# A change to a kernel

A Trainium2 kernel in raw Bass for eight cores. Each change is traced through the code before it is run; then its result is given, and at the end why.

## The inputs

From the reference program:

~~~python
D_MODEL = 1024
BATCH = 8
SEQ = 2048
DEPTH = 1
DEC_BATCH = 16
DEC_SEQ = 16
PAST_LEN = 4096
CHUNK = 64
WINDOW = 128
WIN_CHUNKS = WINDOW // CHUNK
N_HEADS = 16
N_KV_HEADS = 4
HEAD_DIM = 64
GROUP_REP = N_HEADS // N_KV_HEADS
ATTN_WIDTH = N_HEADS * HEAD_DIM
KV_WIDTH = N_KV_HEADS * HEAD_DIM
POOL_WINDOWS = (2, 4, 8, 16)
N_POOL_GROUPS = len(POOL_WINDOWS)
POOL_WIDTH = D_MODEL
POOL_GROUP = POOL_WIDTH // N_POOL_GROUPS
POOL_HIST = max(POOL_WINDOWS) - 1
N_BUCKETS = 32
MAX_DISTANCE = 128
EPS = 1e-6
NEG_INF = -1e30
SPLIT_SIZES = (ATTN_WIDTH, KV_WIDTH, KV_WIDTH, ATTN_WIDTH, POOL_WIDTH, POOL_WIDTH, D_MODEL, D_MODEL)
IN_WIDTH = sum(SPLIT_SIZES)
def setup_inputs(seed: int = 0) -> dict:
    key = jax.random.key(seed)
    ks = jax.random.split(key, 16)
    def nrm(k, shape, scale):
        return jax.random.normal(k, shape, jnp.float32) * scale
    return {
        "x_prompt": nrm(ks[0], (BATCH, SEQ, D_MODEL), 1.0),
        "x_sample": nrm(ks[1], (DEC_BATCH, DEC_SEQ, D_MODEL), 1.0),
        "state_attn_k": nrm(ks[2], (DEPTH, DEC_BATCH, WINDOW, N_KV_HEADS, HEAD_DIM), 1.0),
        "state_attn_v": nrm(ks[3], (DEPTH, DEC_BATCH, WINDOW, N_KV_HEADS, HEAD_DIM), 1.0),
        "state_pool": nrm(ks[4], (DEPTH, DEC_BATCH, POOL_HIST, POOL_WIDTH), 1.0),
        "norm_gain": 1.0 + nrm(ks[5], (DEPTH, D_MODEL), 0.1),
        "w_in": nrm(ks[6], (DEPTH, D_MODEL, IN_WIDTH), D_MODEL ** -0.5),
        "q_norm_gain": 1.0 + nrm(ks[7], (DEPTH, HEAD_DIM), 0.1),
        "k_norm_gain": 1.0 + nrm(ks[8], (DEPTH, HEAD_DIM), 0.1),
        "attn_sinks": nrm(ks[9], (DEPTH, N_HEADS), 1.0),
        "rel_bias": nrm(ks[10], (N_BUCKETS, N_HEADS), 0.5),
        "pool_w": nrm(ks[11], (DEPTH, N_POOL_GROUPS, POOL_GROUP, POOL_GROUP), POOL_GROUP ** -0.5),
        "pool_scale": 1.0 + nrm(ks[12], (DEPTH, POOL_WIDTH), 0.1),
        "w_attn_br": nrm(ks[13], (DEPTH, ATTN_WIDTH, D_MODEL), ATTN_WIDTH ** -0.5),
        "w_pool_br": nrm(ks[14], (DEPTH, POOL_WIDTH, D_MODEL), POOL_WIDTH ** -0.5),
        "w_out": nrm(ks[15], (DEPTH, D_MODEL, D_MODEL), D_MODEL ** -0.5),
    }
~~~

## The kernel

This version passes the check below. Parts that the changes do not touch are left out, as marked.

~~~python
from contextlib import ExitStack
import math
import numpy as np
import concourse.bass as bass
import concourse.mybir as mybir
from concourse.bass_utils import run_bass_kernel_spmd
F32 = mybir.dt.float32
BF16 = mybir.dt.bfloat16
ALU = mybir.AluOpType
AF = mybir.ActivationFunctionType
NCORES = 8
SEQ = 2048
D = 1024
NT = SEQ // 128
NTOK = SEQ + 32
NCH = 5
CH = NTOK // NCH
EPS = 1e-6
RING = 8
XS = 8
GORDER = (3, 2, 1, 0)
NG_GATES = 3
EARLY = 2
EARLY_TILES = (EARLY * CH + 127) // 128
NEW_TILES = [[t for t in range(NT + 1) if (c * CH + 127) // 128 <= t < (c * CH + CH + 127) // 128] for c in range(NCH)]
STORED = [(typ, i) for typ, n in (("k", 2), ("v", 2), ("q", 8), ("ag", 8), ("pu", 8), ("pg", 8), ("ma", 8), ("mp", 8),
                                  ("wa", 8), ("wp", 8), ("wo", 8), ("pw", 2)) for i in range(n)]
NBLK = len(STORED)
def cols(c):
    return slice(c * CH, (c + 1) * CH)
def tile_cols(t):
    return slice(t * 128, min((t + 1) * 128, NTOK))
class Banks:
    def __init__(self):
        self.n = [0] * 8
        self.i = 0
    def rot(self, lo, n):
        self.i += 1
        return self.use(lo + self.i % n)
    def use(self, b):
        self.n[b] += 1
        return (b, self.n[b])
def plan():
    bk = Banks()
    out = []
    def step(kind, *a, banks=(), blocks=()):
        out.append((kind, a, list(banks), list(blocks)))
    waiting = []
    nt = [0]
    def unit(typ, i, c):
        step("qa", typ, i, c, banks=[bk.rot(0, 5)], blocks=[(typ, i, 0)])
        flush()
        waiting.append((typ, i, c))
    def flush():
        while waiting:
            step("qb", *waiting.pop(), banks=[bk.use(5)])
    def turn():
        nt[0] += 1
        return bk.use(6 + nt[0] % 2)
    def xb(t):
        step("xb", t, banks=[turn()])
    def values(t):
        for sq in range(1 if t < NT else 2):
            step("v", t, sq, banks=[turn()], blocks=[("v", 0, 0), ("v", 1, 0)])
# ... lines 65 to 73 left out
        nxt = NEW_TILES[c + 1] if c + 1 < NCH else []
        old = NEW_TILES[c][3:] if c == 0 else NEW_TILES[c]
        for n, (typ, i) in enumerate([("k", 0), ("k", 1), ("q", 0), ("q", 1), ("q", 2), ("q", 3)]):
            unit(typ, i, c)
            for t in nxt[n:n + 1]:
                step("xa", t)
            for t in old[n:n + 1]:
                values(t)
            if n >= 2:
                for t in nxt[n - 2:n - 1]:
                    xb(t)
        if c == 0:
            step("setup", banks=[bk.use(5)])
    step("toeplitz")
    for i in range(4, 8):
        for c in range(NCH):
            unit("q", i, c)
    flush()
    def gate(typ, i, c):
        step("gate", typ, i, c, banks=[bk.rot(0, 8)], blocks=[(typ, i, 0)])
    for i in range(8):
        for c in range(NCH):
            gate("pg", i, c)
    def pool_parts(lo, n):
        its = [(lo + k, GORDER[(lo + k) // NCH], (lo + k) % NCH) for k in range(n)]
        for k in range(n + 2):
            if k < n:
                for j in range(2):
                    yield "pu", its[k] + (j,)
            if 0 < k <= n:
                yield "mix", its[k - 1]
            if k < n:
                yield "pre", its[k]
            if k > 1:
                yield "pool", its[k - 2]
    def pool_step(kind, a, banks):
        if kind == "pu":
            it, g, c, j = a
            step("pu", it, g, j, c, banks=[banks()], blocks=[("pu", 2 * g + j, 0)])
        elif kind == "pool":
            step("pool", *a, banks=[banks(), banks()])
        else:
            step(kind, *a)
        return kind in ("pu", "pool")
# ... lines 118 to 120 left out
    for kind, a in pool_parts(0, NG_GATES * NCH):
# ... lines 122 to 131 left out
    n_first = 2 * EARLY_TILES
    def dense_bank():
        return bk.rot(4, 4)
    def early_parts():
        for jb in range(8):
            for c in range(EARLY):
                for w in range(2):
                    yield "gm1", (jb, c, w)
            for c in range(EARLY):
                if c == 1:
                    yield "th", (jb,)
                for w in range(2):
                    if jb:
                        yield "br1", (jb - 1, c, w)
        for c in range(EARLY):
            for w in range(2):
                yield "br1", (7, c, w)
        for jb in range(8):
            for c in range(EARLY):
                yield "fin", (c, jb)
    def early_step(kind, a):
        if kind == "gm1":
            step("gm1", *a, banks=[dense_bank()], blocks=[(("ma", "mp")[a[2]], a[0], 0)])
        elif kind == "br1":
            step("br1", *a, banks=[dense_bank()], blocks=[(("wa", "wp")[a[2]], a[0], 0)])
        elif kind == "fin":
            step("fin", *a, banks=[dense_bank()], blocks=[("wo", a[1], 0)])
        else:
            step(kind, *a)
        return kind != "th"
    first = list(pool_parts(NG_GATES * NCH, (4 - NG_GATES) * NCH))
    later = list(early_parts())
    n_one, n_two = sum(k in ("pu", "pool") for k, a in first), sum(k != "th" for k, a in later)
    taken = [0]
    def fill(upto, parts, do):
        while parts and (taken[0] < upto or parts[0][0] == "th"):
            taken[0] += do(*parts.pop(0))
    pair = [(0, bk.n[0]), (1, bk.n[1])]
    def scores(item, kt):
        t = item[0]
        if t == 0 and kt == 0:
            return
        step("sc", *item, kt, banks=pair)
    def fill_at(x):
        if x <= 2 * n_first:
            fill(n_one * x / (2 * n_first), first, lambda k, a: pool_step(k, a, dense_bank))
        else:
            fill(n_one + (n_two - 4) * (x - 2 * n_first) / (2 * (len(items) - n_first)), later, early_step)
    scores(items[0], 0)
    scores(items[0], 1)
    for n, item in enumerate(items):
        if n == n_first:
            fill(n_one + 1, first, lambda k, a: pool_step(k, a, dense_bank))
            step("early")
            taken[0] = n_one
        if n + 1 < len(items):
            scores(items[n + 1], 0)
        fill_at(2 * n + 1)
        if n + 1 < len(items):
            scores(items[n + 1], 1)
        od = [bk.use(2), bk.use(3)]
        step("pv", *item, banks=od)
        step("norm", *item, banks=od)
        fill_at(2 * n + 2)
    fill(n_one + n_two + 1, later, early_step)
    step("residual")
    def merge(jb, c):
        step("gm", jb, c, banks=[bk.rot(0, 8), bk.rot(0, 8)], blocks=[("ma", jb, 1), ("mp", jb, 1)])
        step("br", jb, c, banks=[bk.rot(0, 8), bk.rot(0, 8)], blocks=[("wa", jb, 1), ("wp", jb, 1)])
    def final(c):
        for jb in range(8):
            step("fin", c, jb, banks=[bk.rot(0, 8)], blocks=[("wo", jb, 1)])
# ... lines 204 to 209 left out
def build_program():
    nc = bass.Bass("TRN2", target_bir_lowering=False, dynamic_dma_scratch_size=2048)
    def din(name, shape):
        return nc.dram_tensor(name, shape, F32, kind="ExternalInput").ap()
    def dout(name, shape):
        return nc.dram_tensor(name, shape, F32, kind="ExternalOutput").ap()
# ... lines 216 to 225 left out
    rb = din("rb", [32, 16])
# ... lines 227 to 235 left out
    scr = nc.dram_tensor("scr", [16, 128 * 384], F32, kind="Internal").ap()
    steps = plan()
    with ExitStack() as es:
        def sb(name, shape, dt):
            return es.enter_context(nc.sbuf_tensor(name, shape, dt))
        def sem(name):
            return es.enter_context(nc.semaphore(name))
        hT = sb("hT", [128, 8, NTOK], BF16)
        qm = sb("qm", [128, 8, NTOK], BF16)
# ... lines 245 to 253 left out
        xrx = sb("xrx", [128, 2, CH], F32)
        st = sb("st", [128, NT + 1, 4], F32)
        pout = sb("pout", [128, 8, 3, 15], F32)
        ident, bd_bf = cm[:, 0:128], cm[:, 128:256]
        qgcol, kgcol, psc8, sink_t, emask = pars[:, 0:1], pars[:, 1:2], pars[:, 10:18], pars[:, 18:34], pars[:, 34:37]
        mT = qm
        AT = 2080 + 2304 + 2048 + 256 + 256 + 256 + 2048 + 1024 + 1024
        PL = 832 + 3 * 928 + 2 * 928
        arena = sb("arena", [128, AT + PL], F32)
        off = [0]
        def carve(n_f32):
            o = off[0]
            off[0] += n_f32
            return arena[:, o:o + n_f32]
        kT = carve(2080).bitcast(BF16).rearrange("p (b n) -> p b n", b=2)
        vv = carve(2304).bitcast(BF16).rearrange("p (t c) -> p t c", t=18)
        E = carve(2048).bitcast(BF16).rearrange("p (a h q) -> p a h q", a=2, h=16)
        kTst = carve(256).bitcast(BF16).rearrange("p (s b k) -> p s b k", s=2, b=2)
        vst = carve(256).bitcast(BF16).rearrange("p (s c) -> p s c", s=2)
        hist = carve(256).rearrange("p (b s x) -> p b s x", b=8, s=2)
        pt = carve(2048).bitcast(BF16).rearrange("p (i f c) -> p i f c", i=4, f=2)
        praw = carve(1024).bitcast(BF16).rearrange("p (i f c) -> p i f c", i=2, f=2)
        dsb = carve(1024).rearrange("p (i c) -> p i c", i=2)
        mixed = carve(832).bitcast(BF16).rearrange("p (i j c) -> p i j c", i=2, j=2)
        U = carve(2784).rearrange("p (i j c) -> p i j c", i=3, j=2)
        A_, B_ = (carve(928).rearrange("p (j c) -> p j c", j=2) for _ in range(2))
        est = arena[:, AT - 4096:AT].rearrange("p (i c) -> p i c", i=4)
        th1 = arena[:, AT:AT + 1664].bitcast(BF16).rearrange("p (i w c) -> p i w c", i=2, w=4)
        tt = arena[:, AT + 1664:AT + 3328].rearrange("p (i w c) -> p i w c", i=2, w=2)
        z1 = arena[:, AT + 3328:AT + 4992].rearrange("p (w c) -> p w c", w=4)
        pwf = pw_sb[:, :, :].rearrange("p a c -> p (a c)").bitcast(F32)
        xr1 = [arena[:, AT + 4992:AT + 4992 + CH], pwf[:, 0:CH], pwf[:, CH:2 * CH], xrx[:, 0, :], xrx[:, 1, :]]
        xr = arena[:, 0:6 * 4 * CH].rearrange("p (i j c) -> p i j c", i=6, j=4)
        mo = 6 * 4 * CH
        th = arena[:, mo:mo + 2 * CH].bitcast(BF16).rearrange("p (i w c) -> p i w c", i=2, w=2)
        gpf = gp[:, :, :].rearrange("p b n -> p (b n)").bitcast(F32)
        gaf = ga[:, :, :].rearrange("p b n -> p (b n)").bitcast(F32)
        xbuf = gpf[:, 0:XS * 1024].rearrange("p (i c) -> p i c", i=XS)
        hp = gaf[:, 0:2048].bitcast(BF16).rearrange("p (i c) -> p i c", i=4)
        junk = gaf[:, 2048:2560].bitcast(BF16)
        gain_bc = gaf[:, 2560:3584]
        sqr = gaf[:, 3584:4416].bitcast(BF16).rearrange("p (i c) -> p i c", i=4)
        rst = gaf[:, 4416:4416 + 4 * CH].rearrange("p (i c) -> p i c", i=4)
# ... lines 297 to 305 left out
        psum = es.enter_context(nc.psum_tensor("psum", [128, 8 * 512], F32))
        pb = [psum[:, i * 512:(i + 1) * 512] for i in range(8)]
        pb01 = psum[:, 0:1024].rearrange("p (f c) -> p f c", f=2)
        filled = [sem("filled%d" % i) for i in range(8)]
        emptied = [sem("emptied%d" % i) for i in range(8)]
# ... lines 311 to 326 left out
        esink_done = sem("esink_done")
        stat = sem("stat")
        hp_done = sem("hp_done")
        sq_done = sem("sq_done")
        rs_done = sem("rs_done")
        kf_done = sem("kf_done")
        vo_done = sem("vo_done")
        kv_sent = sem("kv_sent")
        s_sent = sem("s_sent")
        toe = sem("toe")
        e_exp = sem("e_exp")
        e_done = sem("e_done")
        st_in = sem("st_in")
        hist_sem = sem("hist_sem")
        o_state = sem("o_state")
        sc_full = sem("sc_full")
        sc_gone = sem("sc_gone")
        pt_full = sem("pt_full")
        th_done = sem("th_done")
        ln_done = sem("ln_done")
        parts = sem("parts")
        rd_done = sem("rd_done")
        o_done = sem("o_done")
        ain = sem("ain")
        halo = sem("halo")
        sums = sem("sums")
        pu_mix = sem("pu_mix")
        po_done = sem("po_done")
        po_sent = sem("po_sent")
        mTd = sem("mTd")
        block = es.enter_context(nc.Block())
        at = {}
        for kind, a, banks, blocks in steps:
            at[(kind,) + a] = banks
        def full(key, i=-1):
            b, u = at[key][i]
            return filled[b], u
        def gone(key, i=-1):
            b, u = at[key][i]
            return emptied[b], u
        order, final_step = [], {}
        for si, (kind, a, banks, blocks) in enumerate(steps):
            for blk in blocks:
                if blk not in final_step:
                    order.append(blk)
                final_step[blk] = si
        number = {blk: i for i, blk in enumerate(order)}
        loads_at = {}
        for i in range(RING, len(order)):
            loads_at.setdefault(final_step[order[i - RING]] + 1, []).append(i)
        units = [a for kind, a, banks, blocks in steps if kind == "qb"]
        items = [a for kind, a, banks, blocks in steps if kind == "pv"]
        merges = [a[0:2] for kind, a, banks, blocks in steps if kind == "br" or (kind == "br1" and a[2] == 1)]
        early_fins = [a for kind, a, banks, blocks in steps if kind == "fin" and a[0] < EARLY]
        last_pool = [("pool",) + a for kind, a, banks, blocks in steps if kind == "pool"][-1]
        sums_at, n_sums = {}, 0
        for kind, a, banks, blocks in steps:
            if kind == "pre":
                n_sums += a[1] + (a[2] == 0)
                sums_at[a] = n_sums
        n_score, owner = {}, [None]
        for kind, a, banks, blocks in steps:
            if kind == "sc":
                n_score[a] = len(owner)
                owner.append(a[0:3])
        def ring_block(blk):
            return ring[:, number[blk] % RING, :].rearrange("p (k c) -> p k c", k=8)
        def item_shape(t, sq):
            return (t * 128, 128) if t < NT else (SEQ + 16 * sq, 16)
        def key_tile(t, sq, kb, kt, hf):
            h = slice(hf * 64, (hf + 1) * 64)
            g = slice((2 * kb + hf) * 64, (2 * kb + hf + 1) * 64)
            if t < NT:
                s = t - 1 + kt
                return kT[h, kb, s * 128:(s + 1) * 128], vv[:, s, g], 128
            if kt == 0:
                return kTst[h, sq, kb, :], vst[:, sq, g], 128
            return kT[h, kb, SEQ + 16 * sq:SEQ + 16 * sq + 16], vv[0:16, NT + sq, g], 16
        NX = NT + 1
        def x_load(e, t):
            n = 128 if t < NT else 32
            e.dma_start(out=xbuf[0:n, t % XS, :], in_=x[t * 128:t * 128 + n, :]).then_inc(x_in[t % XS], 16)
        def residual(e, n):
            c, jb = early_fins[n]
            e.dma_start(out=xr1[n % 5], in_=xT[2 * c + jb // 4, :, (jb % 4) * CH:(jb % 4 + 1) * CH]).then_inc(xr1_in[n % 5], 16)
        @block.sync
        def _(e):
# ... lines 414 to 416 left out
            for t in range(4, XS):
                x_load(e, t)
            e.dma_start(out=tb, in_=rb).then_inc(rb_in, 16)
            e.dma_start(out=G_sb, in_=cG).then_inc(rb_in, 16)
            e.dma_start(out=invc[:, :, :], in_=cINV.rearrange("p (a b) -> p a b", a=8)).then_inc(inv_in, 16)
            for kind, a, banks, blocks in steps:
# ... lines 423 to 427 left out
                elif kind == "toeplitz":
                    e.wait_ge(*gone(("setup",)))
                    e.dma_start(out=scr.rearrange("h (r i) -> h r i", i=384), in_=S_sb.unsqueeze(1).to_broadcast([16, 128, 384])).then_inc(s_sent, 16)
                    e.dma_start(out=hist, in_=hist_in).then_inc(hist_sem, 16)
# ... lines 432 to 434 left out
                                    in_=bass.AP(tensor=scr.tensor, offset=c0 + hh * 8 * 128 * 384, ap=[[383, 128], [128 * 384, 8], [1, 128]])).then_inc(toe, 16)
                    for bq in range(2):
                        e.dma_start(out=sko[bq], in_=skr[bq]).then_inc(o_state, 16)
                        e.dma_start(out=svo[bq], in_=sv[bq, 16:128, :]).then_inc(o_state, 16)
                    e.wait_ge(kf_done, 2)
                    e.dma_start(out=kn, in_=kf).then_inc(kv_sent, 16)
                    e.wait_ge(vo_done, 3)
                    e.dma_start(out=pv, in_=vo[:, 0, :]).then_inc(kv_sent, 16)
                    for bq in range(2):
                        e.dma_start(out=svn[bq], in_=vo[0:16, 1 + bq, :]).then_inc(kv_sent, 16)
                elif kind == "early":
                    e.wait_ge(pu_mix, 20)
                    e.wait_ge(halo, 20)
                    e.wait_ge(po_done, 8)
                    e.wait_ge(*full(last_pool))
                    e.dma_start(out=po, in_=pout[:, :, :, :]).then_inc(po_sent, 16)
                    for n in range(5):
                        residual(e, n)
                elif kind == "residual":
                    e.wait_ge(*full(("pv",) + items[-1]))
                    e.wait_ge(ain, len(items))
                elif kind == "br":
                    jb, c = a
                    if c == EARLY and jb < 6:
                        e.wait_ge(*gone(("br", jb, c)))
                        e.dma_start(out=xr[:, jb, :, :].rearrange("p j c -> p (j c)"), in_=xT[4 + jb]).then_inc(xr_in[jb], 16)
                elif kind == "fin":
                    c, jb = a
                    i = 2 * c + jb // 4
                    dst = yT[i, :, (jb % 4) * CH:(jb % 4 + 1) * CH]
                    e.wait_ge(*gone(("fin", c, jb)))
                    if c < EARLY:
                        n = early_fins.index(a)
# ... lines 468 to 473 left out
            for i in range(5):
                e.wait_ge(y1_sent[i], 16 * len(early_fins[i::5]))
            e.wait_ge(y_sent, 16 * 24)
            e.wait_ge(kv_sent, 16 * 4)
# ... lines 478 to 480 left out
        def _(e):
            def load(i):
                typ, j, _ = order[i]
                e.dma_start(out=ring[:, i % RING, :], in_=wts[STORED.index((typ, j))]).then_inc(w_in[i % RING], 16)
            e.dma_start(out=cm[:, :], in_=cM).then_inc(cm_in, 16)
            e.memset(ones_f, 1.0).then_inc(ones_done, 1)
# ... lines 487 to 493 left out
            for j in range(2):
                e.dma_start(out=pw_sb[:, j, :], in_=wts[STORED.index(("pw", j))]).then_inc(pw_in, 16)
            e.dma_start(out=kTst, in_=skT).then_inc(st_in, 16)
            e.dma_start(out=vst, in_=sv.rearrange("s t c -> t s c")).then_inc(st_in, 16)
            ns = 0
            n_m = 0
            for si, (kind, a, banks, blocks) in enumerate(steps):
# ... lines 501 to 504 left out
                if kind == "pre":
                    it, g, c = a
                    w, b0 = 2 << g, 2 * g
                    L = 432 if c < NCH - 1 else 464
# ... lines 509 to 538 left out
                    if c == 0:
                        F = A if g in (0, 2) else B
# ... lines 541 to 554 left out
        def _(e):
            n_q = n_n = n_m = 0
            e.dma_start(out=g_row, in_=ng).then_inc(gain_in, 16)
            for kind, a, banks, blocks in steps:
# ... lines 559 to 578 left out
                elif kind == "qa":
# ... lines 580 to 582 left out
                    if n_q > 4:
                        e.wait_ge(*full(("qb",) + units[n_q - 5]))
                    e.activation(out=sqr[:, n_q % 4, :], in_=pb[b][:, 0:CH], func=AF.Square).then_inc(sq_done, 1)
                elif kind == "qb":
                    b, u = banks[0]
                    i = units.index(a) + 1
                    e.wait_ge(filled[b], u)
                    if i > 4:
                        e.wait_ge(*gone(("qa",) + units[i - 5]))
                    e.activation(out=rst[:, i % 4, :], in_=pb[b][:, 0:CH], func=AF.Ln, bias=EPS).then_inc(emptied[b], 1)
                    e.wait_ge(emptied[b], u)
                    e.activation(out=rst[:, i % 4, :], in_=rst[:, i % 4, :], func=AF.Exp, scale=-0.5).then_inc(rs_done, 1)
                elif kind == "gate":
                    typ, i, c = a
                    b, u = banks[0]
                    e.wait_ge(filled[b], u)
                    if i == 0 and c == 0:
                        e.wait_ge(hp_done, NX)
                        e.wait_ge(*gone(("qa",) + units[-1]))
                        e.wait_ge(kv_sent, 16 * 4)
                        e.wait_ge(s_sent, 16)
                        e.wait_ge(parts, 7)
                    dst = (ga if typ == "ag" else gp)[:, i, cols(c)]
                    e.activation(out=dst, in_=pb[b][:, 0:CH], func=AF.Silu).then_inc(emptied[b], 1)
                elif kind == "bias":
                    for i, (ab, hh) in enumerate(((0, 0), (0, 1), (1, 0), (1, 1))):
                        e.wait_ge(toe, 16 * 4)
                        e.activation(out=E[:, ab, hh * 8:(hh + 1) * 8, :].rearrange("p h q -> p (h q)"), in_=est[:, i, :], func=AF.Exp).then_inc(e_exp, 1)
                elif kind == "sc":
                    t, sq, kb, kt = a
# ... lines 613 to 618 left out
                    elif n == 1:
                        e.wait_ge(e_exp, 4)
                    e.activation(out=praw[0:nk, n % 2, :, 0:4 * nq], in_=pb01[0:nk, :, 0:4 * nq], func=AF.Exp, scale=0.125).then_inc(sc_gone, 1)
                elif kind == "norm":
                    t, sq, kb = a
                    q0, nq = item_shape(t, sq)
                    b, u = banks[1]
                    n_n += 1
                    e.wait_ge(filled[b], u)
                    if n_n > 2:
                        e.wait_ge(ain, n_n - 2)
                    ds = dsb[:, n_n % 2, 0:4 * nq]
                    e.activation(out=ds, in_=pb[b][:, 0:4 * nq], func=AF.Ln).then_inc(emptied[b], 1)
                    e.wait_ge(emptied[b], u)
                    e.activation(out=ds, in_=ds, func=AF.Exp, scale=-1.0).then_inc(rd_done, 1)
                elif kind == "pu":
                    it, g, j, c = a
                    b, u = banks[0]
                    e.wait_ge(filled[b], u)
                    if it >= 3:
                        e.wait_ge(pu_mix, it - 2)
                        e.wait_ge(halo, it - 1)
                        e.wait_ge(po_done, 2 * ((it - 3 + 1) // NCH))
                    Uj = U[:, it % 3, j, :]
                    if c < NCH - 1:
                        e.activation(out=Uj[:, 16:16 + CH], in_=pb[b][:, 0:CH], func=AF.Copy).then_inc(emptied[b], 1)
                    else:
                        e.activation(out=Uj[:, 16:400], in_=pb[b][:, 0:384], func=AF.Copy)
                        e.activation(out=Uj[:, 400:464].rearrange("p (s x) -> p s x", s=2)[:, :, 16:32], in_=pb[b][:, 384:416].rearrange("p (s x) -> p s x", s=2), func=AF.Copy).then_inc(emptied[b], 1)
                elif kind == "th":
                    jb, = a
                    e.wait_ge(*gone(("gm1", jb, EARLY - 1, 1)))
                    e.activation(out=z1, in_=z1, func=AF.Ln, bias=1.0).then_inc(ln_done, 1)
                    if jb >= 2:
                        e.wait_ge(*gone(("br1", jb - 2, EARLY - 1, 1)))
                    e.wait_ge(ln_done, jb + 1)
                    e.activation(out=th1[:, jb % 2, :, :], in_=z1, func=AF.Exp, scale=-1.0).then_inc(th_done, 1)
                elif kind == "gm1":
                    jb, c, w = a
                    b, u = banks[0]
                    if jb == 0 and c == 0 and w == 0:
                        e.wait_ge(pu_mix, 20)
                        e.wait_ge(halo, 20)
                        e.wait_ge(po_done, 8)
                        e.wait_ge(*full(last_pool))
                    if jb:
                        e.wait_ge(th_done, jb)
                    e.wait_ge(filled[b], u)
                    e.activation(out=z1[:, 2 * c + w, :], in_=pb[b][:, 0:CH], func=AF.Exp, scale=-1.0).then_inc(emptied[b], 1)
                elif kind == "gm":
                    jb, c = a
                    if n_m == 0:
                        e.wait_ge(ain, len(items))
                    for w in range(2):
                        b, u = banks[w]
                        e.wait_ge(filled[b], u)
                        if n_m >= 2:
                            e.wait_ge(*gone(("br",) + merges[2 * 8 + n_m - 2], w))
                        e.activation(out=th[:, n_m % 2, w, :], in_=pb[b][:, 0:CH], func=AF.Tanh, scale=0.5).then_inc(emptied[b], 1)
                    n_m += 1
        @block.vector
        def _(e):
            n_n = n_m = n_vo = 0
            for kind, a, banks, blocks in steps:
# ... lines 683 to 707 left out
                elif kind == "qb":
# ... lines 709 to 715 left out
                    if typ == "k" and c == NCH - 1:
                        e.scalar_tensor_tensor(out=kf[:, i, :], in0=pb[b][:, 256:CH], scalar=gcol, in1=rst[:, n % 4, 256:CH], op0=ALU.mult, op1=ALU.mult).then_inc(kf_done, 1)
                    dst = kT[:, i, cols(c)] if typ == "k" else qm[:, i, cols(c)]
                    e.scalar_tensor_tensor(out=dst, in0=pb[b][:, 0:CH], scalar=gcol, in1=rst[:, n % 4, :], op0=ALU.mult, op1=ALU.mult).then_inc(emptied[b], 1)
                elif kind == "setup":
                    e.wait_ge(par_in, 16)
# ... lines 722 to 731 left out
                    e.wait_ge(parts, 5)
                    e.scalar_tensor_tensor(out=esink[:, 4, :], in0=eparts[:, 1, :], scalar=emask[:, 1:2], in1=esink[:, 3, :], op0=ALU.mult, op1=ALU.add).then_inc(parts, 1)
                    e.wait_ge(parts, 6)
                    e.scalar_tensor_tensor(out=esr[:, :, :, :].rearrange("p b f r -> p (b f r)"), in0=esink[:, 2, :], scalar=emask[:, 2:3], in1=esink[:, 4, :], op0=ALU.mult, op1=ALU.add).then_inc(parts, 1)
                elif kind == "bias":
                    e.wait_ge(e_exp, 4)
# ... lines 738 to 740 left out
                elif kind == "sc":
# ... lines 742 to 746 left out
                    if n > 4:
                        e.wait_ge(*full(("pv",) + owner[n - 4]))
                    e.tensor_tensor(out=pt[0:nk, n % 4, :, 0:4 * nq].rearrange("p f (r q) -> p f r q", r=4),
                                    in0=praw[0:nk, n % 2, :, 0:4 * nq].rearrange("p f (r q) -> p f r q", r=4),
                                    in1=E[0:nk, kt, kb * 8:(kb + 1) * 8, 0:nq].rearrange("p (f r) q -> p f r q", f=2), op=ALU.mult).then_inc(pt_full, 1)
                elif kind == "norm":
                    t, sq, kb = a
                    q0, nq = item_shape(t, sq)
                    b, u = banks[0]
                    n_n += 1
                    ds = dsb[:, n_n % 2, 0:4 * nq]
                    e.wait_ge(rd_done, n_n)
                    e.tensor_tensor(out=ds, in0=pb[b][:, 0:4 * nq], in1=ds, op=ALU.mult).then_inc(emptied[b], 1)
                    e.wait_ge(emptied[b], u)
                    if n_n == 1:
                        e.wait_ge(*gone(("gate", "ag", 7, NCH - 1)))
                    gs = ga[:, kb * 4:(kb + 1) * 4, q0:q0 + nq]
                    e.tensor_tensor(out=gs, in0=ds.rearrange("p (r q) -> p r q", r=4), in1=gs, op=ALU.mult).then_inc(ain, 1)
                elif kind == "pre":
                    it, g, c = a
                    L = 432 if c < NCH - 1 else 464
                    Ui = U[:, it % 3, :, :]
                    e.wait_ge(*gone(("pu", it, g, 0, c)))
                    e.wait_ge(*gone(("pu", it, g, 1, c)))
                    e.wait_ge(halo, it + 1)
                    if c == NCH - 1:
                        e.wait_ge(tail_in, it // NCH + 1)
                    if it:
                        e.wait_ge(pu_mix, it)
                    e.tensor_tensor(out=A_[:, :, 2:L], in0=Ui[:, :, 2:L], in1=Ui[:, :, 1:L - 1], op=ALU.add).then_inc(add1, 1)
                elif kind == "mix":
                    it, g, c = a
                    w = 2 << g
                    F = A_ if g in (0, 2) else B_
                    e.wait_ge(add1, it + 1)
                    e.wait_ge(sums, sums_at[a])
                    if it >= 2:
                        e.wait_ge(*full(("pool", it - 2, GORDER[(it - 2) // NCH], (it - 2) % NCH)))
                    n = CH if c < NCH - 1 else 384
                    ins = e.scalar_tensor_tensor(out=mixed[:, it % 2, :, 0:n], in0=F[:, :, 16:16 + n], scalar=1.0 / w, in1=U[:, it % 3, :, 16:16 + n], op0=ALU.mult, op1=ALU.subtract)
                    if c == NCH - 1:
                        for j in range(2):
                            ins = e.scalar_tensor_tensor(out=mixed[:, it % 2, j, 384:416].rearrange("p (s x) -> p s x", s=2),
                                                         in0=F[:, j, 400:464].rearrange("p (s x) -> p s x", s=2)[:, :, 16:32], scalar=1.0 / w,
                                                         in1=U[:, it % 3, j, 400:464].rearrange("p (s x) -> p s x", s=2)[:, :, 16:32], op0=ALU.mult, op1=ALU.subtract)
                    ins.then_inc(pu_mix, 1)
                elif kind == "pool":
                    it, g, c = a
                    for ob in range(2):
                        b, u = banks[ob]
                        blk = 2 * g + ob
                        e.wait_ge(filled[b], u)
                        gs = gp[:, blk, cols(c)]
                        e.scalar_tensor_tensor(out=gs, in0=pb[b][:, 0:CH], scalar=psc8[:, blk:blk + 1], in1=gs, op0=ALU.mult, op1=ALU.mult).then_inc(emptied[b], 1)
                elif kind == "br1":
                    jb, c, w = a
                    b, u = banks[0]
                    e.wait_ge(filled[b], u)
                    e.wait_ge(th_done, jb + 1)
                    if n_m >= 2:
                        e.wait_ge(mTd, n_m - 1)
                    e.tensor_tensor(out=tt[:, n_m % 2, w, :], in0=pb[b][:, 0:CH], in1=th1[:, jb % 2, 2 * c + w, :], op=ALU.mult).then_inc(emptied[b], 1)
                    n_m += w
                elif kind == "br":
                    jb, c = a
                    for w in range(2):
                        b, u = banks[w]
                        e.wait_ge(filled[b], u)
                        e.wait_ge(*gone(("gm", jb, c), w))
                        if n_m >= 2:
# ... lines 817 to 833 left out
        def _(e):
            ready = set()
            def weights(blocks):
                for blk in blocks:
                    if blk not in ready:
                        ready.add(blk)
                        e.wait_ge(w_in[number[blk] % RING], 16 * (number[blk] // RING + 1))
            def project(bank, blk, src, c):
                wb = ring_block(blk)
                b, u = bank
                if u > 1:
                    e.wait_ge(emptied[b], u - 1)
                for kc in range(8):
                    ins = e.matmul(pb[b][:, 0:CH], lhsT=wb[:, kc, :], rhs=src[:, kc, cols(c)], start=(kc == 0), stop=(kc == 7))
                ins.then_inc(filled[b], 1)
            n_q = 0
            for kind, a, banks, blocks in steps:
# ... lines 851 to 862 left out
                elif kind == "xb":
# ... lines 864 to 871 left out
                    for kc in range(8):
                        ins = e.transpose(out=pb[b][:, :].bitcast(BF16)[:, kc * 128:kc * 128 + n], in_=hp[0:n, t % 4, kc * 128:(kc + 1) * 128], identity=ident[0:n, 0:n])
                    ins.then_inc(filled[b], 1)
                elif kind == "qa":
                    typ, i, c = a
                    weights(blocks)
                    if typ == "k" and i == 0:
                        for t in NEW_TILES[c][-2:]:
                            e.wait_ge(*gone(("xb", t)))
                    project(banks[0], blocks[0], hT, c)
                elif kind == "qb":
# ... lines 883 to 885 left out
                    if u > 1:
                        e.wait_ge(emptied[b], u - 1)
                    e.matmul(pb[b][:, 0:CH], lhsT=bd_bf, rhs=sqr[:, n_q % 4, :], start=True, stop=True).then_inc(filled[b], 1)
                elif kind == "v":
                    t, sq = a
# ... lines 891 to 894 left out
                    if t < 3:
                        e.wait_ge(*gone(("xb", t)))
                    if u > 1:
                        e.wait_ge(emptied[b], u - 1)
                    for kc in range(8):
                        wv = ring[:, number[("v", kc // 4, 0)] % RING, (kc % 4) * 256:(kc % 4 + 1) * 256]
                        ins = e.matmul(pb[b][0:n, 0:256], lhsT=hT[:, kc, t0:t0 + n], rhs=wv, start=(kc == 0), stop=(kc == 7))
                    ins.then_inc(filled[b], 1)
                elif kind == "gate":
                    typ, i, c = a
                    weights(blocks)
                    project(banks[0], blocks[0], hT, c)
                elif kind == "sc":
                    t, sq, kb, kt = a
                    q0, nq = item_shape(t, sq)
                    if t == 0 and kb == 0:
                        e.wait_ge(*gone(("qa",) + units[-1]))
                        e.wait_ge(*gone(("v", NT, 1)))
                    if t == NT:
                        e.wait_ge(st_in, 32)
                    n = n_score[a]
                    if n == 1:
                        for b, u in banks:
                            e.wait_ge(emptied[b], u)
                    else:
                        e.wait_ge(sc_gone, n - 1)
                    for hf in range(2):
                        kk, v_, nk = key_tile(t, sq, kb, kt, hf)
                        ins = e.matmul(pb[hf][0:nk, 0:4 * nq].rearrange("p (r q) -> p r q", r=4), lhsT=kk,
                                       rhs=qm[hf * 64:(hf + 1) * 64, kb * 4:(kb + 1) * 4, q0:q0 + nq], start=True, stop=True)
                    ins.then_inc(sc_full, 1)
                elif kind == "pv":
                    t, sq, kb = a
                    q0, nq = item_shape(t, sq)
                    W = 4 * nq
                    (bo, uo), (bd, ud) = banks
# ... lines 931 to 939 left out
                    kts = [kt for kt in range(2) if a + (kt,) in n_score]
                    for kt in kts:
                        n = n_score[a + (kt,)]
                        e.wait_ge(pt_full, n)
                        first, last = kt == kts[0], kt == kts[-1]
                        nk = key_tile(t, sq, kb, kt, 0)[2]
                        for hf in range(2):
                            kk, v_, nk = key_tile(t, sq, kb, kt, hf)
                            ins = e.matmul(pb[bo][hf * 64:(hf + 1) * 64, 0:W], lhsT=v_, rhs=pt[0:nk, n % 4, hf, 0:W], start=first, stop=last)
                        if last:
                            ins.then_inc(filled[bo], 1)
                        for hf in range(2):
                            ins = e.matmul(pb[bd][hf * 64:(hf + 1) * 64, 0:W], lhsT=ones_bf[0:nk, :], rhs=pt[0:nk, n % 4, hf, 0:W], start=False, stop=last)
                        if last:
                            ins.then_inc(filled[bd], 1)
                elif kind == "pu":
                    it, g, j, c = a
                    weights(blocks)
                    project(banks[0], blocks[0], hT, c)
                elif kind == "pool":
                    it, g, c = a
                    if it == 0:
                        e.wait_ge(pw_in, 32)
                    e.wait_ge(pu_mix, it + 1)
                    wb = pw_sb[:, g // 2, :].rearrange("p (g k c) -> p g k c", g=2, k=2)
                    for ob in range(2):
                        b, u = banks[ob]
                        if u > 1:
                            e.wait_ge(emptied[b], u - 1)
                        for kc in range(2):
                            ins = e.matmul(pb[b][:, 0:CH], lhsT=wb[:, g % 2, kc, ob * 128:(ob + 1) * 128], rhs=mixed[:, it % 2, kc, :], start=(kc == 0), stop=(kc == 1))
                        ins.then_inc(filled[b], 1)
                elif kind == "gm1":
                    jb, c, w = a
                    weights(blocks)
                    project(banks[0], blocks[0], hT, c)
                elif kind == "br1":
                    jb, c, w = a
                    weights(blocks)
                    if jb == 0 and c == 0 and w == 0:
                        e.wait_ge(ain, 2 * EARLY_TILES)
                        e.wait_ge(*gone(last_pool))
                    project(banks[0], blocks[0], (ga, gp)[w], c)
                elif kind == "gm":
# ... lines 984 to 987 left out
                elif kind == "br":
                    jb, c = a
                    weights(blocks)
                    if jb == 0 and c == EARLY:
                        e.wait_ge(ain, len(items))
                    project(banks[0], blocks[0], ga, c)
                    project(banks[1], blocks[1], gp, c)
                elif kind == "fin":
                    c, jb = a
                    weights(blocks)
                    if jb == 0:
                        e.wait_ge(mTd, merges.index((7, c)) + 1)
                    project(banks[0], blocks[0], mT, c)
    return nc
def _bucket_onehot():
# ... lines 1003 to 1012 left out
    G = np.zeros((32, 384), np.float32)
    G[bucket, np.arange(384)] = 1.0
    return G
_CACHE = {}
C_Q, C_K, C_V, C_AG, C_PU, C_PG, C_MA, C_MP = 0, 1024, 1280, 1536, 2560, 3584, 4608, 5632
def _heads(j):
    kb, r = divmod(j, 4)
    return np.concatenate([np.arange(64) + 256 * (2 * kb + hf) + 64 * r for hf in range(2)])
def _lay_weights(win, wa, wp, wo, pw):
    def cut(w, cs):
        return w[:, cs].reshape(8, 128, 128).transpose(1, 0, 2).reshape(128, 1024)
# ... lines 1024 to 1045 left out
def kernel(x_prompt, x_sample, state_attn_k, state_attn_v, state_pool, norm_gain, w_in,
# ... lines 1047 to 1062 left out
    par[:, 0] = np.tile(f(q_norm_gain)[0], 2)
    par[:, 1] = np.tile(f(k_norm_gain)[0], 2)
# ... lines 1065 to 1107 left out
~~~

## The check

Each version is built for the chip and then run in the instruction-level simulator with its race detector on. The run must end, and the outputs must be finite and agree with the reference within bounds. A version can fail by a data race, a semaphore race, a deadlock, NaN or inf, wrong values, a read of memory that it has not written, or a refusal by the build. The simulator fills memory that was never written with NaN and refuses most reads of bytes that still belong to an earlier tile.

## Change 1, to the kernel above

~~~diff
--- before.py
+++ after.py
@@ -86,7 +86,7 @@
             step("setup", banks=[bk.use(5)])
     step("toeplitz")
     for i in range(4, 8):
-        for c in range(NCH):
+        for c in range(EARLY):
             unit("q", i, c)
     flush()
     def gate(typ, i, c):
@@ -159,9 +159,28 @@
         else:
             step(kind, *a)
         return kind != "th"
-    first = list(pool_parts(NG_GATES * NCH, (4 - NG_GATES) * NCH))
+    def query_parts():
+        its = [(i, c) for c in range(EARLY, NCH) for i in range(4, 8)]
+        for k in range(len(its) + 1):
+            if k < len(its):
+                yield "ra", its[k]
+            if k:
+                yield "rb", its[k - 1]
+    def first_step(kind, a):
+        if kind == "ra":
+            nra[0] += 1
+            step(kind, *a, banks=[bk.use(4 + nra[0] % 2)], blocks=[("q", a[0], 1)])
+            return True
+        if kind == "rb":
+            step(kind, *a, banks=[bk.rot(6, 2)])
+            return True
+        return pool_step(kind, a, lambda: bk.rot(6, 2))
+    nra = [0]
+    qs, ps = list(query_parts()), list(pool_parts(NG_GATES * NCH, (4 - NG_GATES) * NCH))
+    first = sorted([((k + 0.5) / len(qs), 0, p) for k, p in enumerate(qs)] + [((k + 0.5) / len(ps), 1, p) for k, p in enumerate(ps)], key=lambda e: e[0:2])
+    first = [p for _, _, p in first]
     later = list(early_parts())
-    n_one, n_two = sum(k in ("pu", "pool") for k, a in first), sum(k != "th" for k, a in later)
+    n_one, n_two = sum(k in ("pu", "pool", "ra", "rb") for k, a in first), sum(k != "th" for k, a in later)
     taken = [0]
     def fill(upto, parts, do):
         while parts and (taken[0] < upto or parts[0][0] == "th"):
@@ -174,14 +193,14 @@
         step("sc", *item, kt, banks=pair)
     def fill_at(x):
         if x <= 2 * n_first:
-            fill(n_one * x / (2 * n_first), first, lambda k, a: pool_step(k, a, dense_bank))
+            fill(n_one * x / (2 * n_first), first, first_step)
         else:
             fill(n_one + (n_two - 4) * (x - 2 * n_first) / (2 * (len(items) - n_first)), later, early_step)
     scores(items[0], 0)
     scores(items[0], 1)
     for n, item in enumerate(items):
         if n == n_first:
-            fill(n_one + 1, first, lambda k, a: pool_step(k, a, dense_bank))
+            fill(n_one + 1, first, first_step)
             step("early")
             taken[0] = n_one
         if n + 1 < len(items):
@@ -278,6 +297,7 @@
         U = carve(2784).rearrange("p (i j c) -> p i j c", i=3, j=2)
         A_, B_ = (carve(928).rearrange("p (j c) -> p j c", j=2) for _ in range(2))
         est = arena[:, AT - 4096:AT].rearrange("p (i c) -> p i c", i=4)
+        sq2 = B_.rearrange("p j c -> p (j c)")[:, 0:CH].bitcast(BF16).rearrange("p (i c) -> p i c", i=2)
         th1 = arena[:, AT:AT + 1664].bitcast(BF16).rearrange("p (i w c) -> p i w c", i=2, w=4)
         tt = arena[:, AT + 1664:AT + 3328].rearrange("p (i w c) -> p i w c", i=2, w=2)
         z1 = arena[:, AT + 3328:AT + 4992].rearrange("p (w c) -> p w c", w=4)
@@ -339,6 +359,8 @@
         st_in = sem("st_in")
         hist_sem = sem("hist_sem")
         o_state = sem("o_state")
+        sq2_done = sem("sq2_done")
+        rs2_done = sem("rs2_done")
         sc_full = sem("sc_full")
         sc_gone = sem("sc_gone")
         pt_full = sem("pt_full")
@@ -377,6 +399,7 @@
         units = [a for kind, a, banks, blocks in steps if kind == "qb"]
         items = [a for kind, a, banks, blocks in steps if kind == "pv"]
         merges = [a[0:2] for kind, a, banks, blocks in steps if kind == "br" or (kind == "br1" and a[2] == 1)]
+        later_q = [a for kind, a, banks, blocks in steps if kind == "ra"]
         early_fins = [a for kind, a, banks, blocks in steps if kind == "fin" and a[0] < EARLY]
         last_pool = [("pool",) + a for kind, a, banks, blocks in steps if kind == "pool"][-1]
         sums_at, n_sums = {}, 0
@@ -631,6 +654,24 @@
                     e.activation(out=ds, in_=pb[b][:, 0:4 * nq], func=AF.Ln).then_inc(emptied[b], 1)
                     e.wait_ge(emptied[b], u)
                     e.activation(out=ds, in_=ds, func=AF.Exp, scale=-1.0).then_inc(rd_done, 1)
+                elif kind == "ra":
+                    b, u = banks[0]
+                    n = later_q.index(a) + 1
+                    e.wait_ge(filled[b], u)
+                    if n == 1:
+                        e.wait_ge(pu_mix, NG_GATES * NCH)
+                    if n > 2:
+                        e.wait_ge(*full(("rb",) + later_q[n - 3]))
+                    e.activation(out=sq2[:, n % 2, :], in_=pb[b][:, 0:CH], func=AF.Square).then_inc(sq2_done, 1)
+                elif kind == "rb":
+                    b, u = banks[0]
+                    n = later_q.index(a) + 1
+                    e.wait_ge(filled[b], u)
+                    if n > 2:
+                        e.wait_ge(*gone(("ra",) + later_q[n - 3]))
+                    e.activation(out=xrx[:, n % 2, :], in_=pb[b][:, 0:CH], func=AF.Ln, bias=EPS).then_inc(emptied[b], 1)
+                    e.wait_ge(emptied[b], u)
+                    e.activation(out=xrx[:, n % 2, :], in_=xrx[:, n % 2, :], func=AF.Exp, scale=-0.5).then_inc(rs2_done, 1)
                 elif kind == "pu":
                     it, g, j, c = a
                     b, u = banks[0]
@@ -762,6 +803,12 @@
                         e.wait_ge(*gone(("gate", "ag", 7, NCH - 1)))
                     gs = ga[:, kb * 4:(kb + 1) * 4, q0:q0 + nq]
                     e.tensor_tensor(out=gs, in0=ds.rearrange("p (r q) -> p r q", r=4), in1=gs, op=ALU.mult).then_inc(ain, 1)
+                elif kind == "rb":
+                    i, c = a
+                    n = later_q.index(a) + 1
+                    b, u = at["ra", i, c][0]
+                    e.wait_ge(rs2_done, n)
+                    e.scalar_tensor_tensor(out=qm[:, i, cols(c)], in0=pb[b][:, 0:CH], scalar=qgcol, in1=xrx[:, n % 2, :], op0=ALU.mult, op1=ALU.mult).then_inc(emptied[b], 1)
                 elif kind == "pre":
                     it, g, c = a
                     L = 432 if c < NCH - 1 else 464
@@ -912,6 +959,10 @@
                         e.wait_ge(*gone(("v", NT, 1)))
                     if t == NT:
                         e.wait_ge(st_in, 32)
+                    if kb == 1:
+                        c = min(q0 + nq - 1, NTOK - 1) // CH
+                        if c >= EARLY:
+                            e.wait_ge(*gone(("ra", 7, c)))
                     n = n_score[a]
                     if n == 1:
                         for b, u in banks:
@@ -952,6 +1003,17 @@
                             ins = e.matmul(pb[bd][hf * 64:(hf + 1) * 64, 0:W], lhsT=ones_bf[0:nk, :], rhs=pt[0:nk, n % 4, hf, 0:W], start=False, stop=last)
                         if last:
                             ins.then_inc(filled[bd], 1)
+                elif kind == "ra":
+                    i, c = a
+                    weights(blocks)
+                    project(banks[0], blocks[0], hT, c)
+                elif kind == "rb":
+                    b, u = banks[0]
+                    if u > 1:
+                        e.wait_ge(emptied[b], u - 1)
+                    n = later_q.index(a) + 1
+                    e.wait_ge(sq2_done, n)
+                    e.matmul(pb[b][:, 0:CH], lhsT=bd_bf, rhs=sq2[:, n % 2, :], start=True, stop=True).then_inc(filled[b], 1)
                 elif kind == "pu":
                     it, g, j, c = a
                     weights(blocks)
~~~

### Trace

1. The hunks in order.
 - plan: units q4..q7 now run only c = 0, 1.
 - plan: `query_parts` yields 12 "ra"/"rb" pairs (c = 2..4, i = 4..7). `first_step` puts ra on banks 4/5 and rb and pool parts on banks 6/7; `first` merges both lists; `n_one` counts them.
 - `fill_at` and the n_first fill use `first_step`.
 - `sq2`: two bf16 slots inside `B_`.
 - Semaphores `sq2_done`, `rs2_done`, and the list `later_q`.
 - Scalar: Square into sq2, Ln and Exp into `xrx[:, n % 2, :]`.
 - Vector: rb multiplies the ra bank by xrx into qm.
 - PE: a wait for ra 7 on kb = 1 scores, and the ra and rb matmuls.

2. Merge order. `qs` has 24 entries and `ps` (5 iterations, it = 15..19) has 25. The tail of qs is ra#12 at 21.5/24 = .896, rb#11 at .9375, rb#12 at .979. The tail of ps is mix 19 at 22.5/25 = .90, pool 18 at .94, pool 19 at .98. The merged end is ra#12, mix 19, rb#11, pool 18, rb#12, pool 19. Thus `last_pool` comes just after rb#12.

3. Banks of ra. `bk.use(4 + nra[0] % 2)` gives 5, 4, 5, 4. Does ra#3 deadlock on bank 5? It needs the emptied count of ra#1, which Vector gives in rb#1. PE issues ra#1, ra#2, rb#1, ra#3, so rb#1's matmul is already issued. Scalar's Square for #1 needs `filled` of ra#1 and `pu_mix` 15, which comes from mix 14, before this phase. No cycle. Bank users keep one `emptied` increment each: Vector for ra, the Ln for rb.

4. sq2 bytes. `B_` starts at AT + 832 + 2784 + 928 = AT + 4544; sq2 takes 416 words, AT+4544..4960, and 832 bf16 splits into 2 x 416. Is B_ in use? Group 0 (it 15..19) has `F = A_`, and group 1 (it 10..14) reads B_ up to mix 14. `if n == 1: e.wait_ge(pu_mix, NG_GATES * NCH)` waits for 15 mixes, which covers the B_ reads by mix. GpSimd's sum lines for group 0 are partly left out. z1 spans AT+3328..4992 and overlaps sq2, but gm1 first waits `full(last_pool)`, and by the TensorE page matmuls complete in program order, so rb#12's read of sq2 is over. Slot reuse: Square n waits for the filled count of rb n-2, which closes it.

5. Reads of qm. Tile 6 ends at 895, 895 // 416 = 2, so item 13 (kb 1) waits for `gone(("ra", 7, 2))`. Is that ra issued on PE before the score? ra (7,2) is the fourth pair, while the score of item 13 is emitted at n = 12, after `fill_at(24)` of 28, so yes. Vector writes i = 4, 5, 6 of that c before 7 in its queue. Tiles 7 and on come after the forced fill. Tiles 0..5 end at 767, c ≤ 1, covered by `gone(("qa",) + units[-1])`. kb 0 uses only q0..q3.

6. Ring. Four blocks ("q", i, 1) and two pu blocks are live together, six of RING = 8. Each load waits for the final step of the block eight earlier, which belongs to finished gates and pool groups; no overcommitment appears.

7. xrx, the riskiest buffer. Its other users are `xr1[3] = xrx[:, 0, :]` and `xr1[4] = xrx[:, 1, :]`, written by the sync queue in "early": it waits for `pu_mix` 20, `halo` 20, `po_done` 8 and `full(last_pool)`, then issues `residual(e, n)` for n = 0..4. Before the change nothing used xrx earlier. Within rb the chain is: the Ln writes xrx and increments emptied[b]; the Exp rewrites xrx in place and increments rs2_done; Vector waits for rs2_done and reads xrx. For rb#12, n % 2 = 0, so the slot is xrx[:, 0, :], exactly xr1[3]. For rb#11 it is xrx[:, 1, :].

8. Does any of sync's four waits imply that rb#12's Exp and Vector read are done? `pu_mix` 20 comes from mix 19, which precedes rb#11 and rb#12 in Vector's queue. `halo` and `po_done` come from pool bookkeeping, which no printed rb line feeds. That leaves `full(last_pool)`, the second bank of pool 19.

9. Trace that bank. In this phase only rb and the pool parts call `rot(6, 2)`, so banks alternate. If rb#11 takes X, pool 18 takes Y, X; rb#12 takes Y; pool 19 takes X, Y. Pool 19's second matmul waits for emptied[Y] from rb#12, which is the Ln's increment. So `full(last_pool)` implies that rb#12's Ln finished, and no more. Pool 19's first bank X waits for pool 18's second Vector evacuation, which in Vector's queue follows rb#11's multiply but precedes rb#12's. Nothing covers rb#12's Exp (`out=xrx[:, n % 2, :], in_=xrx[:, n % 2, :]`) or Vector's `in1=xrx[:, n % 2, :]`.

10. Can a later line save it? Scalar's rb holds `e.wait_ge(emptied[b], u)` only between Ln and Exp. Sync's queue has no wait on rs2_done, on ra's emptied counts, or on a score that depends on ra (7,4). The po DMA before the residual loads is not awaited, and no queue order would stand in for a semaphore. So the DMA of residual n = 3 writes xrx[:, 0, :] unordered against Scalar's read and write and Vector's read for (i, c) = (7, 4). The wait chain cannot imply it, whatever the timing.

11. Remaining places. qgcol is a [128,1] scalar; the rb operands are one PSUM bank and one SBUF tile into SBUF, legal on VectorE. The rb matmul is a single start/stop group in its own bank. New semaphores have one producer each. No NaN source appears, since sq2 and xrx are written before each read.

12. Forecast: the fault met first is the missing order between the residual load into xrx[:, 0, :] and the last rb. The race detector should report it as a data race on SBUF; wrong values for q block 7, chunk 4 would be its consequence. The left-out lines include GpSimd code, but the "early" waits are printed in full.

Verdict before the run: it fails with a data race (chance of passing: 6 in 100).

### Result

The version failed with a data race.

~~~text
RaceCondition: Single-core race (core 0)
WRITE(xrx) without proper synchronization with prior op READ(xrx) which is DVE instruction #255, but this WRITE is only synchronized with DVE instructions through #253. The current op is SDMA packets on HWDGE queue of SP (qSPDynamicHW) engines 0,1,2,3,4,5,6,7,8,9,10,11,12,13,14,15 (#39 on engine 0).
Prior Instruction I-2891 : DVE TensorScalarPtr out=[dt.bfloat16@qm_set+16224:[[16640, 128], [1, 416]]] in=[dt.float32@psum_set+2048:[[4096, 128], [1, 416]], dt.float32@pars_set:[[37, 128], [1, 1]], dt.float32@xrx_set:[[832, 128], [1, 416]]] op0=AluOpType.mult reverse0=False op1=AluOpType.mult reverse1=False apply_transpose=False is_tensor_scalar_addr=False is_scalar_tensor_tensor=True is_tensor_tensor_scan=False negate_second_output=False  update:S[emptied4]++1
Current Instruction I-102 :  SP DMACopy out=[dt.float32@xrx_set:[[832, 128], [1, 416]]] in=[dt.float32@xT_set+426400:[[1664, 128], [1, 416]]] queue=qSPDynamicHW mode=Copy oob_is_err=True cce_op=AluOpType.bypass single_packet=False ant_dge_precooked=True  update:S[xr1_in3]+=16
~~~

## Trying a fix

Steps 9 and 10 found this: DVE #255, updating emptied4, is the multiply of (7, 4); the xr1_in3 load into xrx[:, 0, :] reaches only DVE #253. "early" must wait for that multiply, which also follows rs2_done and rb#11's read of slot 1.

~~~diff
--- before.py
+++ after.py
@@ -472,4 +472,5 @@
                     e.wait_ge(*full(last_pool))
                     e.dma_start(out=po, in_=pout[:, :, :, :]).then_inc(po_sent, 16)
+                    e.wait_ge(*gone(("ra",) + later_q[-1]))
                     for n in range(5):
                         residual(e, n)
~~~

The new wait takes the emptied count of Vector's last query multiply, so both halves of xrx are free before either load. All rb steps precede "early" and need nothing that sync issues after it, so no cycle forms. Later users of bank 4 first wait for this count, so their increments are ordered. The remaining risk is a second fault, likely in the left-out ring or GpSimd lines, hidden by the first one. Chance of passing: 85 in 100.

The patched version passed the check.

The patched version passed: the run confirms the order that the new wait gives, in the simulator only, as it was not run on a chip. The patch cures the fault and keeps the change whole. It gives up one overlap: the loads n = 0..2, which do not touch `xrx`, now also stand behind the multiply, and so does n = 4, whose slot was already ordered. The same wait placed just before the load n = 3 would also order it after the multiply and would leave n = 0..2 free of it; that form was not run.

## Why change 1 failed

The rule is in the code and the message: engines meet only through semaphores, and a wait orders only what comes before the increment it counts. Before the change no printed line used `xrx` ahead of the residual loads, so sync's four waits were enough. The architecture page of the Trainium skill calls unsynced access to the same memory a real hazard, so a chip could load residual data into the factor being read; not run.

The trace in hindsight. Steps 7 to 10 decided it, naming the buffer, slot and pair that the message reports.

Step 5 says "Tiles 7 and on come after the forced fill." Counted as step 5 counts the items, item 14 is tile 7 with kb 0, and its scores are emitted at n = 13, before the fill under `if n == n_first:`. This does no harm: those scores read only q0..q3, and the kb 1 scores of tile 7 are emitted at n = 14, after that fill and behind the wait on `gone(("ra", 7, c))`.

Step 6 rested on ring waits only partly printed, and step 4 left GpSimd's sums to unseen lines. The patched version keeps both pieces of code and passes, which settles those two for the simulator.

To carry over. When a change gives an existing buffer a new earlier use, check that each later writer's waits reach the new use's last accesses, reads and writes alike, here Vector's multiply, and not merely a bank's release by an earlier instruction of that chain.
